# A change to a kernel

A Trainium2 kernel in raw Bass. Each change is traced through the code before it is run; then its result is given, and at the end why.

## The inputs

From the reference program:

~~~python
D_MODEL = 1024
BATCH = 1
SEQ = 256
DEPTH = 2
PLE_DIM = 256
N_EVEN = (DEPTH + 1) // 2
N_ODD = DEPTH // 2
SSD_HEADS = 16
SSD_HEAD_DIM = 64
SSD_INNER = SSD_HEADS * SSD_HEAD_DIM
SSD_GROUPS = 2
SSD_HPG = SSD_HEADS // SSD_GROUPS
SSD_STATE = 128
SSD_CONV = 4
SSD_CHUNK = 128
SSD_XBC = SSD_INNER + 2 * SSD_GROUPS * SSD_STATE
SC_DIM = 1024
SC_CONV = 3
MIX_IN = SSD_INNER + SSD_XBC + SSD_HEADS + 3 * SC_DIM
MIX_OUT = SSD_INNER + SC_DIM
ATTN_HEADS = 16
ATTN_KV_HEADS = 4
ATTN_GROUP = ATTN_HEADS // ATTN_KV_HEADS
ATTN_HEAD_DIM = 64
WINDOW = 128
ATTN_BLOCK = 128
QKV_DIM = (ATTN_HEADS + 2 * ATTN_KV_HEADS) * ATTN_HEAD_DIM
D_FF = ((8 * D_MODEL + 3 * 256 - 1) // (3 * 256)) * 256
ALPHA = (2 * DEPTH) ** 0.25
BETA = (8 * DEPTH) ** -0.25
LN_EPS = 1e-5
RMS_EPS = 1e-5
DEPTH_2 = 1
CHUNK = 64
D_MIX = D_MODEL
HEAD_DIM = 64
D_RWKV = D_MIX // 2
D_SB = D_MIX - D_RWKV
H_RWKV = D_RWKV // HEAD_DIM
H_SB = D_SB // HEAD_DIM
DECAY_LORA = 64
ICLR_LORA = 64
VRES_LORA = 32
def setup_inputs(seed=0):
    out = dict(first_inputs(seed))
    for name, value in second_inputs(seed + 1).items():
        if name != "x":
            out[name + "_2"] = value
    for name, value in third_inputs(seed + 2).items():
        if name != "x":
            out[name + "_3"] = value
    return out
def setup_inputs(seed=0):
    import zlib
    import numpy as np
    out = dict(_drawn_inputs(seed))
    spreads = {}
    factors = {'ssd_conv_b': 6.449,
     'ssd_d': 3.119,
     'ssd_norm_w': 8.0,
     'b_qkv': 5.614,
     'attn_sinks': 8.0,
     'b_o': 3.273,
     'b_ple_gate': 6.59,
     'norm1_g_2': 5.566,
     'norm2_g_2': 18.833,
     'decay_up_2': 4.528,
     'iclr_a0_2': 7.187,
     'k_k_2': 53.048,
     'k_a_2': 3.154,
     'lnx_w_2': 64.0,
     'lnx_b_2': 64.0,
     'q_norm_g_2': 33.081,
     'k_norm_g_2': 45.304,
     'sb_out_g_2': 54.048,
     'router_b_2': 53.896,
     'exp_b1_2': 41.088,
     'exp_b2_2': 64.0,
     'b_ada_3': 4.96,
     'g_pre_3': 3.423,
     'g_post_3': 37.76,
     'g_q_lat_3': 24.439,
     'g_kv_lat_3': 16.622,
     'b_merge_3': 64.0}
    for name, (base, spread) in spreads.items():
        noise = np.random.default_rng([zlib.crc32(name.encode()), seed]).standard_normal(out[name].shape)
        drawn = base * np.exp(spread * noise) if base else spread * noise
        out[name] = jnp.asarray(drawn.astype(out[name].dtype))
    for name, factor in factors.items():
        out[name] = (out[name] * factor).astype(out[name].dtype)
    return out
~~~

## The kernel

This version passes the check below. Parts that the changes do not touch are left out, as marked.

~~~python
import numpy as np
from contextlib import ExitStack
import concourse.bass as bass
from concourse import mybir
F32 = mybir.dt.float32
I32 = mybir.dt.int32
BF16 = mybir.dt.bfloat16
U32 = mybir.dt.uint32
ALU = mybir.AluOpType
ACT = mybir.ActivationFunctionType
AX = mybir.AxisListType.X
P = 128
TOK = 256
NB = TOK // P
D = 1024
DT = D // P
DEPTH = 2
PANEL = 256
KG = 8
RING = 6
SLOT = KG * PANEL
ALPHA = (2 * DEPTH) ** 0.25
# ... lines 23 to 27 left out
FF_T = D_FF // P
# ... lines 29 to 54 left out
    at, out = 0, {}
# ... lines 56 to 74 left out
        half = width // 2
# ... lines 76 to 109 left out
    def __init__(self, sem):
        self.sem, self.base, self.raised = sem, 0, 0
    def at(self, n):
        return self.base + n
# ... lines 114 to 118 left out
    def close(self, n):
        self.base += n
class Core:
# ... lines 122 to 128 left out
        self.ring = self.sb("ring", [P, RING, SLOT])
        self.ps = ctx.enter_context(nc.psum_tensor("ps", [P, 8, 512], F32))
        self.panel_loaded = [self.counter(f"panel_loaded{s}") for s in range(RING)]
        self.panel_used = self.counter("panel_used")
        self.first_done = self.counter("first_tile_done")
# ... lines 134 to 139 left out
        self.sem_f, self.sem_g, self.sem_h = self.counter("stage_aux"), self.counter("stage_aux2"), self.counter("stage_end")
        self.shared = [self.counter(f"layer_signal{i}") for i in range(64)]
# ... lines 142 to 145 left out
        self.stream, self.issued, self.used = panels_in_turn(STREAM_1), 0, 0
        self.turn = 0
    def sb(self, name, shape, dt=F32):
        return self.ctx.enter_context(self.nc.sbuf_tensor(name, shape, dt))
    def counter(self, name):
        return Signal(self.ctx.enter_context(self.nc.semaphore(name)))
    def v(self, name, i=0, parts=P):
        at, n = self.v_at[name]
        return self.vec[0:parts, at + i:at + i + 1]
    def vs(self, name):
        at, n = self.v_at[name]
        return self.vec[:, at:at + n]
    def m(self, name, i=0, w=None):
        at, n = self.m_at[name]
# ... lines 160 to 165 left out
    def link(self, which, eng):
        sig = self.chain[which]
        def link(ins):
            sig.base += 1
            ins.then_inc(sig.sem, 1)
            eng.wait_ge(sig.sem, sig.base)
        return link
def next_panel(core, pe):
    i = core.turn
    slot = i % RING
# ... lines 176 to 181 left out
        name, j, k0, kn = core.stream[i]
        slot = i % RING
# ... lines 184 to 188 left out
class NormTail:
    def __init__(self, core, out, src, gain, shift):
        self.core, self.out, self.src, self.gain, self.shift_of = core, out, src, gain, shift
        self.scaled, self.ready = core.sem_g, core.sem_h
    def sums(self, pe):
        pass
# ... lines 195 to 202 left out
    def shift(self, act):
        for k in range(DT):
            act.wait_ge(self.scaled.sem, self.scaled.at(k + 1))
            act.activation(self.out[:, k, :], self.out[:, k, :], ACT.Identity, bias=self.shift_of(k)).then_inc(self.ready.sem, 1)
    def wait(self, pe, k):
        pe.wait_ge(self.ready.sem, self.ready.at(k + 1))
    def close(self):
        self.scaled.close(DT)
        self.ready.close(DT)
    def run(self):
        with self.core.block() as block:
            @block.vector
            def _(dve):
                self.scale(dve)
            @block.scalar
            def _(act):
                self.shift(act)
        self.close()
class Woven:
    def __init__(self, programs):
        self.waiting = [[program, 0] for program in programs]
        self.slot = 0
    def advance(self):
        for entry in self.waiting:
            while entry[1] is not None and entry[1] <= self.slot:
                entry[1] = next(entry[0], None)
        self.slot += 1
    def rest(self):
        while any(entry[1] is not None for entry in self.waiting):
            self.advance()
class Weave:
    def __init__(self, pe=(), act=(), dve=(), pool=()):
# ... lines 235 to 241 stand in the diff
    sources, hooks = {p[0]: p[1] for p in parts}, {p[0]: p[2] for p in parts if len(p) > 2}
    mine = []
    i = core.used
    while i < len(core.stream) and (core.stream[i][0] in sources or core.stream[i][0].startswith("ada")):
# ... lines 246 to 248 left out
    own = [i for i in mine if core.stream[i][0] in sources]
    kt = {n: max([core.stream[i][2] + core.stream[i][3] for i in own if core.stream[i][0] == n]) for n in sources}
    pairs = list(dict.fromkeys(core.stream[i][0:2] for i in own))
    pair_of = {i: pairs.index(core.stream[i][0:2]) for i in own}
    last_panel = {pair_of[i]: i for i in own}
    assert len(tiles) == 2 * len(pairs), name
    order = {}
    counts = {"act": 0, "dve": 0}
    for i, t in enumerate(tiles):
# ... lines 258 to 268 stand in the diff
            issue_panels(core, sp, mine[-1] + 1 + RING)
            if sync_work is not None:
                sync_work(sp)
        @block.tensor
        def _(pe):
            woven = weave.on("pe", pe)
            if source is not None:
                source.sums(pe)
            for i in own:
                panel, j, k0, kn = core.stream[i]
                turn, w = next_panel(core, pe)
# ... lines 280 to 295 stand in the diff
                    elif last:
                        mm.then_inc(core.first_done.sem, 1)
                    if last:
                        woven.advance()
            woven.rest()
            assert core.turn > mine[-1]
        def evacuations(eng, which):
# ... lines 303 to 314 stand in the diff
            woven.rest()
        @block.scalar
        def _(act):
            if act_work is not None:
# ... lines 319 to 324 left out
        def _(dve):
# ... lines 326 to 328 left out
            if head is not None:
                head(dve, core.link("dve", dve))
            evacuations(dve, "dve")
        @block.gpsimd
# ... lines 333 to 345 stand in the diff
        for _ in program(eng):
            slot += 1
            yield slot
    return run
def bcast(ap, shape):
    return ap.to_broadcast(shape)
def copy_tiles(core, dst, eng="act", func=None, bias=None, scale=1.0):
    def take(m):
# ... lines 354 to 359 left out
class Loaded:
    def __init__(self, sig):
        self.sig = sig
    def wait(self, pe, k):
        if k == 0:
            pe.wait_ge(self.sig.sem, self.sig.at(16))
    def sums(self, pe):
        pass
# ... lines 368 to 375 left out
    def close(self):
        pass
class RmsNorm(NormTail):
    def __init__(self, core, out, g, scale, shift):
        gs = core.gain
        super().__init__(core, out, core.x, lambda k: gs[:, k:k + 1], lambda k: shift[:, k:k + 1])
        self.g, self.one_less = g, scale
        self.squared, self.var, self.rooted, self.summed, self.inverse = core.sem_a, core.sem_b, core.sem_c, core.sem_d, core.sem_e
    def sums(self, pe):
        core = self.core
# ... lines 386 to 390 left out
        core = self.core
# ... lines 392 to 397 left out
        core = self.core
# ... lines 399 to 404 left out
    def close(self):
        super().close()
        self.squared.close(DT)
        for sig in (self.var, self.rooted, self.summed, self.inverse):
            sig.close(1)
def ssd_layer(core, run, s):
    nc, ps = core.nc, core.ps
    ident = core.m("ident")
    def sb(name, shape):
        return s.enter_context(nc.sbuf_tensor(name, shape, F32))
# ... lines 415 to 420 left out
    parts, part_of = (s.enter_context(nc.sbuf_tensor(name, [3 * 32, w], BF16)) for name, w in (("acs_parts", TOK), ("acs_select", 32)))
# ... lines 422 to 432 left out
    def conv(link, dve, dst, src, w, n, bias=None):
# ... lines 434 to 441 left out
    tiles = []
    for t in range(XBC_T):
        def take(e, p_, t=t):
            if t >= 2:
                e.wait_ge(conv_done.sem, conv_done.at(t - 1))
            return e.activation(xbp[:, t % 2, 4:4 + TOK], p_, ACT.Copy)
# ... lines 448 to 453 left out
        def take(e, p_, t=t):
            e.wait_ge(core.act_evac.sem, core.act_evac.at(C0 + t + 1))
            return e.tensor_tensor(scp[:, t, 4:4 + TOK], scp[:, t, 4:4 + TOK], p_, ALU.mult)
        def after(e, link, wait_tile, t=t):
# ... lines 458 to 461 left out
        def take(e, p_, t=t):
            return e.tensor_tensor(y_sc[:, t, :], y_sc[:, t, :], p_, ALU.mult)
# ... lines 464 to 486 left out
        link = core.link("act", act)
# ... lines 488 to 508 left out
        link(dve.scalar_tensor_tensor(out=dt[:, :], in0=dt[:, :], scalar=0.0, in1=ab[:, :], op0=ALU.max, op1=ALU.add))
# ... lines 510 to 517 left out
        def turn_x(c):
            for t in range(DT):
                mm = pe.transpose(ps[:, 6 + t // 4, (t % 4) * P:(t % 4) * P + P], xbc[:, t, c * P:c * P + P], ident)
            mm.then_inc(x_turned.sem, 1)
# ... lines 522 to 540 left out
        for _ in range(14):
# ... lines 542 to 545 left out
        for n, src in enumerate([dt[:, 0:P], dt[:, P:2 * P], acs[:, 0:P], acs[:, P:2 * P], dte[:, :]]):
# ... lines 547 to 585 left out
        for _ in range(6):
# ... lines 587 to 589 left out
        for _ in range(6):
            yield
        for part in range(3):
# ... lines 593 to 603 left out
        for _ in range(FIRST - 15):
# ... lines 605 to 627 left out
        link = core.link("dve", dve)
        for _ in range(13):
# ... lines 630 to 638 left out
        for _ in range(2):
# ... lines 640 to 718 left out
    def close():
        for sig, n in ((acs_split, 1), (x_loaded, 16), (dtw_loaded, 16), (vec_loaded, 16), (mat_loaded, 16), (core.sem_e, 1)):
            sig.close(n)
        for sig, n in zip(core.shared, (1, 1, 1, XBC_T, 3, 1, 1, NB, NB, 1, 1, 1, 1, 1, *(SSD_HEADS,) * 5, DT, DT, DT, 1, 1, 1, DT, 1, 1)):
            sig.close(n)
    programs = ((step_sums, stepped(tensor)), (steps, conditions, stepped(scalar)), (stepped(vector),), (stepped(gpsimd),),
# ... lines 725 to 736 stand in the diff
        sig = self.sem[name]
        eng.wait_ge(sig.sem, sig.at(self.n * self.each[name] + i))
    def inc(self, name):
        return self.sem[name].sem, 1
    def hook(self, pe, k):
        self.wait(pe, "ready", k + 1)
# ... lines 743 to 752 stand in the diff
        self.wait(pe, "x_added_up", 1)
        pe.matmul(ps[:, 4, 0:TOK], ones, self.run.offset[:, :], start=True, stop=True).then_inc(*self.inc("csummed"))
# ... lines 755 to 767 left out
    def scalar(self, act):
        core, x, sq = self.core, self.core.x, self.run.sq
# ... lines 770 to 780 left out
        for k in range(DT):
            self.wait(act, "scaled", k + 1)
            act.activation(x[:, k, :], x[:, k, :], ACT.Identity, bias=self.b(k)).then_inc(*self.inc("ready"))
    def vector(self, dve):
        core, ps, x, run, rstd = self.core, self.core.ps, self.core.x, self.run, self.core.rstd
        link = core.link("dve", dve)
# ... lines 787 to 803 left out
        link(dve.scalar_tensor_tensor(out=late, in0=late, scalar=self.alpha, in1=across(run.shift, 2), op0=ALU.mult, op1=ALU.add))
# ... lines 805 to 815 left out
        link(dve.scalar_tensor_tensor(out=run.shift[:, :], in0=run.offset[:, :], scalar=-1.0, in1=run.offset[:, :], op0=ALU.mult,
                                      op1=ALU.mult))
# ... lines 818 to 837 left out
    def __init__(self, core, run, first):
        self.core, self.run, self.first = core, run, first
        self.squared, self.var, self.rooted, self.summed, self.inverse = core.sem_a, core.sem_b, core.sem_c, core.sem_d, core.sem_e
    def tensor(self, pe):
        core = self.core
# ... lines 843 to 857 left out
        core = self.core
# ... lines 859 to 865 left out
    def close(self):
        self.squared.close(DT)
        for sig in (self.var, self.rooted, self.summed, self.inverse):
            sig.close(1)
ADA_BANK = 3
class Modulations:
    def __init__(self, core, run):
        self.core, self.run = core, run
        self.rows_ready, self.folded = core.shared[40:42]
        self.last = {name: max(i for i, p in enumerate(core.stream) if p[0] == name) for name in ("ada2", "ada3")}
    def step(self, pe):
        core = self.core
        i, w = next_panel(core, pe)
        name, j = core.stream[i][0:2]
        which = 0 if name == "ada2" else 1
# ... lines 881 to 889 left out
        for _ in range(n):
            self.step(pe)
    def finish(self, n, name, out, bias, slot):
        core, ps, rows = self.core, self.core.ps, self.run.rows
        half = out.shape[-1] // 2
# ... lines 895 to 913 left out
    def __init__(self, core, signals, prob, pt, st, mask):
        self.core, self.prob, self.pt, self.st, self.mask = core, prob, pt, st, mask
        names = ("scored", "largest", "shifted", "exped", "summed_up", "inverted", "normed", "turned", "copied", "weighed", "stored")
        self.sem = dict(zip(names, signals))
    def wait(self, eng, name, n):
        eng.wait_ge(self.sem[name].sem, self.sem[name].at(n))
    def inc(self, name):
        return self.sem[name].sem, 1
    def close(self, pairs):
        for name, sig in self.sem.items():
            sig.close(2 * pairs if name in ("scored", "largest") else pairs)
    def scores(self, pe, p):
        ps, S, W = self.core.ps, self.SCORE_AT, self.W
# ... lines 927 to 939 left out
        ps, ident = self.core.ps, self.core.m("ident")
# ... lines 941 to 949 left out
        ps, pt, T, W = self.core.ps, self.pt, self.TURN_AT, self.W
# ... lines 951 to 1009 left out
class WindowAttention(PairedAttention):
    def __init__(self, core, run):
        super().__init__(core, core.shared[42:53], run.prob, run.att_pt, run.st, "band")
        self.run = run
        self.v_turned, self.v_copied = core.shared[53:55]
# ... lines 1015 to 1031 left out
    def keep(self, dve, p, out):
        return dve.tensor_copy(self.run.o[:, p, :].rearrange("p (b n) -> p b n", n=P), out)
    def hook(self, pe, k):
        self.wait(pe, "stored", k + 1)
    def tensor(self, pe):
        ps, fill = self.core.ps, self.run.modulations.fill
# ... lines 1038 to 1072 left out
    def vector(self, dve):
        core = self.core
# ... lines 1075 to 1079 left out
        for p in range(8):
# ... lines 1081 to 1085 left out
            if p == 3:
                dve.wait_ge(core.panel_used.sem, core.panel_used.at(self.run.last_qkv + 1))
# ... lines 1088 to 1095 left out
BIAS_PARTS, N_BIAS = 3, 3 * D
class BiasParts:
    def __init__(self, core, s, bias):
        self.core, self.bias = core, bias
        self.rest = s.enter_context(core.nc.sbuf_tensor("bias_rest", [BIAS_PARTS * N_EXPERTS, N_BIAS], F32))
        self.loaded, self.cast, self.left = core.shared[58:61]
    def scalar(self, act):
        E, bias, rest = N_EXPERTS, self.bias, self.rest
        yield UP0
        for i in range(BIAS_PARTS):
            act.dma_start(rest[i * E:(i + 1) * E, :], self.core.a["eb"]).then_inc(self.loaded.sem, 16)
        yield UP0 + 9
        act.wait_ge(self.loaded.sem, self.loaded.at(16 * BIAS_PARTS))
        act.activation(bias[:, :], rest[:, :], ACT.Copy).then_inc(self.cast.sem, 1)
        yield UP0 + 15
        act.wait_ge(self.left.sem, self.left.at(1))
        act.activation(bias[E:2 * E, :], rest[E:2 * E, :], ACT.Copy)
        yield UP0 + 17
        act.activation(bias[2 * E:, :], rest[2 * E:, :], ACT.Copy).then_inc(self.cast.sem, 1)
# ... lines 1115 to 1127 stand in the diff
WOUT0 = 44
UP0, DN0, PG0, PP0, QKV0, WO0 = 52, 96, 104, 112, 120, 132
UP1, DN1, PG1, PP1, END_A = 140, 184, 192, 200, 208
class FirstRun:
    def __init__(self, core, s):
        def sb(name, shape):
            return s.enter_context(core.nc.sbuf_tensor(name, shape, F32))
        sizes = [("y_sc", 2048), ("z", 2048), ("xbc", 3072), ("scp", 2080), ("xdt", 2048), ("xde", 1024), ("hst", 1024), ("xbp", 520),
                 ("seg", 512), ("ex", 768), ("wl", 768)]
        at, total = offsets(sizes)
# ... lines 1138 to 1154 left out
        self.ffn_h, self.gate, self.qkv, self.o = (view(n, "p (t n) -> p t n", n=TOK) for n in ("ffn_h", "gate", "qkv", "o"))
# ... lines 1156 to 1162 left out
        core.cond = sb("cond", [P, 2, DT, 63])
# ... lines 1164 to 1167 left out
    tiles = []
    for j in range(FF_T):
        def gate(e, ps, j=j):
            return e.activation(h[:, j, :], ps, ACT.Silu)
        def up(e, ps, j=j):
# ... lines 1173 to 1176 left out
def embedding_tiles(core, run, layer, first):
    gate, x = run.gate, core.x
    tiles = [("act", copy_tiles(core, lambda m: gate[:, m, :], func=ACT.Sigmoid, bias=lambda m: core.v("b_ple", layer * DT + m))(m), None)
             for m in range(DT)]
    for m in range(DT):
        def take(e, ps, m=m):
            core.wait_tile(e, first + m)
            return e.tensor_tensor(gate[:, m, :], gate[:, m, :], ps, ALU.mult)
        def after(e, link, wait_tile, m=m):
# ... lines 1186 to 1189 left out
def first_block(core, bias):
    nc = core.nc
    with ExitStack() as s:
        run = FirstRun(core, s)
        parts_of_bias = BiasParts(core, s, bias)
# ... lines 1195 to 1204 stand in the diff
            return ("act", lambda e, p: e.activation(run.qkv[:, m, :], p, ACT.Identity, bias=core.v("b_qkv", m)), None)
        def attended(m):
            which, add, _ = norms[2].tile(m)
            def take(e, p):
                e.wait_ge(run.residual_ready.sem, run.residual_ready.at(m + 1))
                return add(e, p)
            return (which, take, None)
        tiles = ssd_tiles + [norms[0].tile(m) for m in range(DT)]
# ... lines 1213 to 1237 left out
        parts = [("w_in", x_of), ("w_out", lambda k: y_sc[:, k, :] if k < DT else xd[:, k - DT, :], mixed),
                 ("ffn_up0", x_of, norms[0].hook), ("ffn_dn0", lambda k: run.ffn_h[:, k, :], hidden(UP0)),
                 ("ple_g0", x_of, norms[1].hook), ("ple_p0", lambda k: run.p_in[:, 0, k, :], embeddings),
# ... lines 1241 to 1255 stand in the diff
        for name, sig in norms[0].sem.items():
            sig.close(4 * norms[0].each[name])
        window.close(8)
        for sig, n in ((mods.rows_ready, 2), (mods.folded, 2), (window.v_turned, 1), (window.v_copied, 1), (run.residual_ready, DT),
                       (run.x_added, 2 * DT), (run.p_loaded, 16)):
            sig.close(n)
class Mixer2:
    def __init__(self, core, s, y):
# ... lines 1264 to 1269 left out
        at, total = offsets(sizes)
        arena = s.enter_context(nc.sbuf_tensor("mix2_arena", [P, total], F32))
        def view(name, pattern=None, first=0, length=None, **dims):
            lo = at[name][0] + first
            part = arena[:, lo:lo + (length or at[name][1] - first)]
            assert first + (length or 0) <= at[name][1] or name in ("xx", "scratch"), name
            return part if pattern is None else part.rearrange(pattern, **dims)
        tiles = dict(pattern="p (t n) -> p t n", n=TOK)
# ... lines 1278 to 1287 left out
        self.mm = view("mm", "p (n i j t) -> p n i j t", i=2, j=2, t=C)
# ... lines 1289 to 1296 left out
        self.y_sq = view("mm", first=0, length=1024, **tiles)
# ... lines 1298 to 1308 left out
    ps = core.ps
# ... lines 1310 to 1324 left out
    reused = core.shared[28:]
    sem = {n: reused[i] if i < len(reused) else core.counter("rwkv_" + n) for i, n in enumerate(names)}
    b2.rwkv_signals, b2.y_done = sem.values(), sem["y_done"]
    b2.rounds_copied = sem["copied"]
    def wait(eng, name, n):
        eng.wait_ge(sem[name].sem, sem[name].at(n))
# ... lines 1331 to 1524 left out
        for half in range(2):
# ... lines 1526 to 1621 left out
        for slot in range(18, 30):
# ... lines 1623 to 1647 left out
        link = core.link("dve", dve)
        both = core.m("lt64", 0, 2 * C)
# ... lines 1650 to 1756 left out
        def advance(c):
            wait(dve, "stepped", c + 1)
            new = ps[:, STEP_BANK[c], TOK:2 * TOK].rearrange("p (t v) -> p t v", v=HD)
            dve.tensor_tensor(st[:, c + 1], new, bcast(fac[:, :, c:c + 1], [P, T4, HD]), ALU.mult).then_inc(*inc("state_ready"))
# ... lines 1761 to 1764 left out
        def halves_of(t, half):
            return t.rearrange("p t (b a n) -> p t b a n", a=2, n=C)[:, :, :, half]
# ... lines 1767 to 1783 left out
        for half in range(2):
# ... lines 1785 to 1791 left out
        sums = ps[:, 4:6, :].rearrange("p a (b n) -> p (a b) n", n=TOK)
# ... lines 1793 to 1822 left out
    ps, ident = core.ps, core.m("ident")
# ... lines 1824 to 1833 left out
    sem = dict(zip(names, core.shared))
    b2.qk_var, opened = core.shared[len(names):len(names) + 2]
    def wait(eng, name, n):
        eng.wait_ge(sem[name].sem, sem[name].at(n))
# ... lines 1838 to 1912 left out
        for i, (src, last) in enumerate(((q, K0), (k, V0))):
# ... lines 1914 to 1946 left out
        link = core.link("dve", dve)
# ... lines 1948 to 2008 left out
        norm = NormTail(core, b2.h, core.x, lambda k: core.gain[:, k:k + 1], lambda k: shift1[:, k:k + 1])
# ... lines 2010 to 2013 left out
        tiles = [("act", copy_tiles(core, lambda m: b2.z[:, m, 1:])(m), None) for m in range(C_RWKV_T)]
# ... lines 2015 to 2021 left out
class OutputHalves:
    BANK = 4
    def __init__(self, core, y):
        self.core, self.y = core, y
        self.views = []
# ... lines 2027 to 2067 left out
def second_block(core, bias):
# ... lines 2069 to 2071 left out
    with ExitStack() as s:
# ... lines 2073 to 2075 left out
        rw = s.enter_context(nc.sbuf_tensor("router_w", [P, DT, N_EXPERTS], F32))
# ... lines 2077 to 2079 left out
class ClosingNorm:
    ORDER, BANK = (0, 1, 4, 5, 2, 3, 6, 7), 0
    def __init__(self, core, sq):
        self.core, self.sq = core, sq
        self.squared, self.var, self.rooted, self.summed, self.inverse, self.kept = (
            core.sem_a, core.sem_b, core.sem_c, core.sem_d, core.sem_e, core.sem_f)
# ... lines 2086 to 2118 left out
    def __init__(self, sig, eng, u, per_turn):
        self.sig, self.eng, self.u, self.per_turn, self.n = sig, eng, u, per_turn, 0
# ... lines 2121 to 2126 left out
def mixture_of_experts(core, h, norm, bias, ring, rw):
    nc, ps = core.nc, core.ps
    E, S = N_EXPERTS, UNIT
    X = UNITS - E
    ident = core.m("ident")
    with ExitStack() as s:
        def sb(name, shape, dt=F32):
            return s.enter_context(nc.sbuf_tensor("moe_" + name, shape, dt))
# ... lines 2135 to 2179 left out
        def copy_gathered(act, n):
            act.wait_ge(gathered.sem, gathered.at(n))
            act.activation(xt[:, :], ps[:, 6, :], ACT.Copy).then_inc(xt_ready.sem, 1)
        def copy_turned(act, n):
            act.wait_ge(xt_turned.sem, xt_turned.at(n))
            act.activation(xg[:, :, :, :].rearrange("p c a s -> p (c a s)"), ps[:, 7, :], ACT.Copy).then_inc(xg_ready.sem, 1)
        def scatter(pe, u):
            pe.wait_ge(copied.sem, copied.at(u))
# ... lines 2188 to 2195 left out
        def add(dve, u):
            for n, (q, i) in enumerate(((0, 0), (0, 1), (1, 0), (1, 1))):
                part = acc[:, 4 * i + 2 * q:4 * i + 2 * q + 2, :]
# ... lines 2199 to 2201 left out
        with ExitStack() as s2:
            def sb2(name, shape, dt=F32):
                return s2.enter_context(nc.sbuf_tensor("route_" + name, shape, dt))
# ... lines 2205 to 2208 left out
            ecol, onehot = sb2("ecol", [3 * E, 2]), sb2("onehot", [3 * E, X])
            cf = sb2("cf", [1, 2, 3, E])
# ... lines 2211 to 2219 stand in the diff
                    pool.memset(acc[:, :, :], 0.0)
                    pool.memset(ytok[:, :], 0.0)
                    pool.memset(selt[:, :], 0.0).then_inc(cleared.sem, 1)
                @block.tensor
                def _(pe):
# ... lines 2225 to 2231 left out
                    for k in range(DT):
                        norm.wait(pe, k)
# ... lines 2234 to 2236 left out
                        if k % 4 == 3:
                            mm.then_inc(turned.sem, 1)
# ... lines 2239 to 2257 left out
                    mm.then_inc(turned_cols.sem, 1)
                    turn_gathered(pe, 1)
                    pe.wait_ge(hot.sem, hot.at(1))
# ... lines 2261 to 2542 left out
        def sb(name, shape, dt=F32):
            return s.enter_context(core.nc.sbuf_tensor("third_" + name, shape, dt))
# ... lines 2545 to 2571 left out
    def wait(eng, name, n):
        eng.wait_ge(sem[name].sem, sem[name].at(n))
# ... lines 2574 to 2678 left out
    def close():
        for name, n in zip(names, (1, 1, 1, 1, 1, 3, 1, 1, MLA_ROPES + MB_ROPES, MLA_ROPES + MB_ROPES, MLA_ROPES + MB_ROPES, DT, 4, 4, 1)):
            sem[name].close(n)
# ... lines 2682 to 2705 left out
    def wait(eng, name, n):
        eng.wait_ge(sem[name].sem, sem[name].at(n))
# ... lines 2708 to 2819 left out
    def close():
        for name in names:
            sem[name].close(2 * PAIRS if name == "scored" else PAIRS)
# ... lines 2823 to 2875 left out
            def take(e, p):
                return e.scalar_tensor_tensor(out=gated, in0=gated, scalar=1.0, in1=p, op0=ALU.add, op1=ALU.mult)
# ... lines 2878 to 2882 left out
            def take(e, p):
                e.activation(b3.out_sq[:, m, :], p, ACT.Square, scale=0.5).then_inc(core.sem_a.sem, 1)
                return e.activation(out[:, m, :], p, ACT.Copy, scale=b3.gg[:, m:m + 1])
# ... lines 2886 to 2894 left out
        def wait(eng, name, n):
            eng.wait_ge(b3.sem[name].sem, b3.sem[name].at(n))
# ... lines 2897 to 2922 left out
def blocks_kernel(nc, a):
    with ExitStack() as ctx:
        core = Core(nc, a, ctx)
        with ExitStack() as s:
            bias = s.enter_context(nc.sbuf_tensor("bias_parts", [BIAS_PARTS * N_EXPERTS, N_BIAS], BF16))
# ... lines 2928 to 2951 left out
def layout(i):
# ... lines 2953 to 3015 left out
    a["w_out3"] = panels(f["w_out_3"][0])
    a["positions"] = np.ascontiguousarray(np.broadcast_to(f["positions_3"].astype(np.int32).reshape(1, TOK), (P, TOK)))
    return a
# ... lines 3019 to 3025 stand in the diff
    a["out"] = nc.dram_tensor("out_dram", (P, DT, TOK), F32, kind="ExternalOutput").ap()
    blocks_kernel(nc, a)
    r = run_bass_kernel_spmd(nc, [{f"{n}_dram": v for n, v in arrays.items()}], core_ids=[0])
    out = r.results[0]["out_dram"]
    return np.ascontiguousarray(out.transpose(2, 1, 0)).reshape(1, TOK, D)
~~~

## The check

Each version is built for the chip and then run in the instruction-level simulator with its race detector on. The run must end, and the outputs must be finite and agree with the reference within bounds. A version can fail by a data race, a semaphore race, a deadlock, NaN or inf, wrong values, a read of memory that it has not written, or a refusal by the build. The simulator fills memory that was never written with NaN and refuses most reads of bytes that still belong to an earlier tile.

## Change 1, to the kernel above

~~~diff
--- before.py
+++ after.py
@@ -235,7 +235,7 @@
         self.programs = {"pe": pe, "act": act, "dve": dve, "pool": pool}
     def on(self, which, eng):
         return Woven([program(eng) for program in self.programs[which]])
-def linear(core, name, src, tiles, head=None, act_work=None, pool_work=None, source=None, sync_work=None, weave=None, banks=4):
+def linear(core, name, src, tiles, head=None, act_work=None, pool_work=None, source=None, sync_work=None, weave=None, banks=4, seven=None):
     nc = core.nc
     weave = weave or Weave()
     parts = [(name, src)] if src is not None else name
@@ -258,11 +258,28 @@
         counts[t[0]] += 1
         order[i] = (t[0], counts[t[0]])
     evac = {"act": core.act_evac, "dve": core.dve_evac}
-    BANKS = banks
+    fast = [seven is not None and seven.takes(n, j) for n, j in pairs]
+    fast_panels = [i for i in own if fast[pair_of[i]]]
+    units = [(q, i) for q in range(len(pairs)) for i in own if pair_of[i] == q and (fast[q] or i == last_panel[q])]
+    unit_of = {i: n for n, (_, i) in enumerate(units)}
+    bank_of, reused, user = {}, {}, {}
+    for n, (q, i) in enumerate(units):
+        for c in range(2):
+            bank = seven.SETS[n % 2][c] if seven is not None and pairs[q][0] in seven.names else (2 * q + c) % banks
+            bank_of[n, c], reused[n, c] = bank, user.get(bank)
+            user[bank] = (n, c)
     def wait_tile(eng, i):
         which, n = order[i]
         eng.wait_ge(evac[which].sem, evac[which].at(n))
     core.wait_tile = wait_tile
+    def wait_bank(pe, n, c):
+        if reused[n, c] is not None:
+            n, c = reused[n, c]
+            q, i = units[n]
+            if fast[q]:
+                pe.wait_ge(seven.combined.sem, seven.combined.at(fast_panels.index(i) + 1))
+            else:
+                wait_tile(pe, 2 * q + c)
     with core.block() as block:
         @block.sync
         def _(sp):
@@ -280,16 +297,36 @@
                 assert turn == i, (turn, i)
                 last = k0 + kn == kt[panel]
                 hook = hooks.get(panel) if j == 0 else None
-                for c in range(2):
-                    t = 2 * pair_of[i] + c
-                    if k0 == 0 and t >= BANKS:
-                        wait_tile(pe, t - BANKS)
+                q = pair_of[i]
+                n = unit_of[i if fast[q] else last_panel[q]]
+                if fast[q]:
+                    wait_bank(pe, n, 0)
+                    wait_bank(pe, n, 1)
+                    half, f = kn // 2, fast_panels.index(i)
+                    for product in seven.ORDER:
+                        bank, at = bank_of[n, seven.PLACE[product][0]], seven.PLACE[product][1] * P
+                        seven.wait(pe, product, f, panel, j, k0)
+                        for p in range(half):
+                            if hook is not None and product in (1, 2):
+                                hook(pe, k0 + p + (product - 1) * half)
+                            mm = pe.matmul(core.ps[:, bank, at:at + P], seven.weight(w, f, half, product, p),
+                                           seven.moving(panel, sources[panel], k0, half, product, p), start=(p == 0), stop=(p == half - 1))
+                        if product == 6:
+                            mm.then_inc(core.first_done.sem, 1)
+                    mm.then_inc(core.panel_used.sem, 1)
+                    if last:
+                        woven.advance()
+                        woven.advance()
+                for c in range(0 if fast[q] else 2):
+                    t = 2 * q + c
+                    if k0 == 0:
+                        wait_bank(pe, n, c)
                     for k in range(kn):
                         if source is not None and i == mine[0] and c == 0:
                             source.wait(pe, k)
                         if hook is not None and c == 0:
                             hook(pe, k0 + k)
-                        mm = pe.matmul(core.ps[:, t % BANKS, 0:TOK], w[:, k * PANEL + c * P:k * PANEL + c * P + P],
+                        mm = pe.matmul(core.ps[:, bank_of[n, c], 0:TOK], w[:, k * PANEL + c * P:k * PANEL + c * P + P],
                                        sources[panel](k0 + k), start=(k0 + k == 0), stop=(k0 + k == kt[panel] - 1))
                     if c == 1:
                         mm.then_inc(core.panel_used.sem, 1)
@@ -303,12 +340,37 @@
             link = core.link(which, eng)
             woven = weave.on(which, eng)
             for i, (e, take, after) in enumerate(tiles):
+                q, c = i // 2, i % 2
+                n = unit_of[last_panel[q]]
+                if fast[q] and c == 0:
+                    for panel in [panel for panel in own if pair_of[panel] == q]:
+                        f, u = fast_panels.index(panel), unit_of[panel]
+                        if which == "act":
+                            eng.wait_ge(core.first_done.sem, core.first_done.at(u + 1))
+                            seven.copy_first(eng, f, core.ps[:, bank_of[u, 0], 0:P])
+                            continue
+                        if f >= 2:
+                            older = fast_panels[f - 2]
+                            for t in (2 * pair_of[older], 2 * pair_of[older] + 1):
+                                if older == last_panel[pair_of[older]] and order[t][0] == "act":
+                                    wait_tile(eng, t)
+                        seven.combine_first(eng, link, f, core.ps[:, bank_of[u, 0], :])
+                        eng.wait_ge(core.panel_used.sem, core.panel_used.at(panel + 1))
+                        seven.combine_rest(eng, f, core.ps[:, bank_of[u, 1], :])
+                        if panel != last_panel[q]:
+                            seven.keep(eng, link, f, core.stream[panel])
                 if e == which:
-                    if i % 2 == 0:
-                        eng.wait_ge(core.first_done.sem, core.first_done.at(i // 2 + 1))
+                    if fast[q]:
+                        f = fast_panels.index(last_panel[q])
+                        eng.wait_ge(seven.combined.sem, seven.combined.at(f + 1))
+                        part = seven.tile(f, c)
                     else:
-                        eng.wait_ge(core.panel_used.sem, core.panel_used.at(last_panel[i // 2] + 1))
-                    take(eng, core.ps[:, i % BANKS, 0:TOK]).then_inc(evac[which].sem, 1)
+                        if c == 0:
+                            eng.wait_ge(core.first_done.sem, core.first_done.at(n + 1))
+                        else:
+                            eng.wait_ge(core.panel_used.sem, core.panel_used.at(last_panel[q] + 1))
+                        part = core.ps[:, bank_of[n, c], 0:TOK]
+                    take(eng, part).then_inc(evac[which].sem, 1)
                     if after is not None:
                         after(eng, link, wait_tile)
                 woven.advance()
@@ -333,13 +395,111 @@
         def _(pool):
             if pool_work is not None:
                 pool_work(pool)
-            weave.on("pool", pool).rest()
+            woven = weave.on("pool", pool)
+            if seven is not None:
+                for q in range(len(pairs)):
+                    for f, i in enumerate(fast_panels):
+                        if pair_of[i] == q:
+                            seven.sums(pool, f, i, fast_panels)
+                    woven.advance()
+                    woven.advance()
+            woven.rest()
     core.used = mine[-1] + 1
     if source is not None:
         source.close()
-    core.first_done.close(len(tiles) // 2)
+    core.first_done.close(len(units))
     core.act_evac.close(counts["act"])
     core.dve_evac.close(counts["dve"])
+    if seven is not None:
+        seven.close(len(fast_panels))
+class SevenProducts:
+    ORDER = (1, 5, 7, 6, 2, 3, 4)
+    PLACE = {1: (0, 0), 6: (0, 1), 5: (0, 2), 7: (0, 3), 2: (1, 0), 3: (1, 1), 4: (1, 2)}
+    SETS = ((0, 1), (2, 6))
+    BUFFERS = 2
+    SUMMED = {5: 1, 7: 2, 6: 3, 3: 4}
+    TURNED = {5: 1, 7: 2, 6: 3, 4: 4}
+    def __init__(self, core, s, parts, signals):
+        def sb(name, shape):
+            return s.enter_context(core.nc.sbuf_tensor("seven_" + name, shape, F32))
+        self.core, self.names, self.groups = core, tuple(parts), {}
+        self.first_pair, self.moving_of, self.keepers = {}, {}, {}
+        for name, (first, moving, keeper, groups) in parts.items():
+            self.first_pair[name], self.moving_of[name], self.keepers[name] = first, moving, keeper
+            for k0, n in groups.items():
+                self.groups[name, k0] = n
+        self.weights = sb("weights", [P, self.BUFFERS, 3, KG // 2, P])
+        self.stage, self.part = sb("stage", [P, 2, 2 * TOK]), sb("part", [P, 3 * P])
+        self.second = sb("second", [P, P])
+        self.summed, self.turned, self.copied, self.combined = signals
+    def takes(self, name, j):
+        return name in self.first_pair and j >= self.first_pair[name]
+    def tile(self, n, c):
+        return self.stage[:, n % 2, c * TOK:c * TOK + TOK]
+    def wait(self, pe, product, f, name, j, k0):
+        if product in self.SUMMED:
+            pe.wait_ge(self.summed.sem, self.summed.at(4 * f + self.SUMMED[product]))
+        if product in self.TURNED and j == self.first_pair[name]:
+            pe.wait_ge(self.turned.sem, self.turned.at(4 * self.groups[name, k0] + self.TURNED[product]))
+    def weight(self, w, f, half, product, p):
+        tile = {1: (p, 0), 2: (half + p, 0), 4: (half + p, 1), 7: (p, 1)}.get(product)
+        if tile is None:
+            return self.weights[:, f % self.BUFFERS, {5: 0, 6: 1, 3: 2}[product], p, :]
+        at = tile[0] * PANEL + tile[1] * P
+        return w[:, at:at + P]
+    def moving(self, name, source, k0, half, product, p):
+        if product in self.TURNED:
+            return self.moving_of[name](product, k0, p)
+        k, b = {1: (p, 0), 2: (half + p, 0), 3: (half + p, 1)}[product]
+        return source(k0 + k)[:, b * P:b * P + P]
+    def sums(self, pool, f, i, fast_panels):
+        core, summed = self.core, self.summed
+        slot, kn = i % RING, core.stream[i][3]
+        pool.wait_ge(core.panel_loaded[slot].sem, core.panel_loaded[slot].at(16 * (i // RING + 1)))
+        if f >= self.BUFFERS:
+            pool.wait_ge(core.panel_used.sem, core.panel_used.at(fast_panels[f - self.BUFFERS] + 1))
+        w = core.ring[:, slot, 0:kn * PANEL].rearrange("p (h k c n) -> p h k c n", h=2, c=2, n=P)
+        a11, a12, a21, a22 = w[:, 0, :, 0, :], w[:, 1, :, 0, :], w[:, 0, :, 1, :], w[:, 1, :, 1, :]
+        s1, s2, s4 = (self.weights[:, f % self.BUFFERS, n, 0:kn // 2, :] for n in range(3))
+        pool.tensor_tensor(s1, a21, a22, ALU.add).then_inc(summed.sem, 1)
+        pool.tensor_tensor(a21, a11, a21, ALU.subtract).then_inc(summed.sem, 1)
+        pool.wait_ge(summed.sem, summed.at(4 * f + 1))
+        pool.tensor_tensor(s2, s1, a11, ALU.subtract).then_inc(summed.sem, 1)
+        pool.wait_ge(summed.sem, summed.at(4 * f + 3))
+        pool.tensor_tensor(s4, a12, s2, ALU.subtract).then_inc(summed.sem, 1)
+    def turn(self, dve, n, upper, lower, t1, t2, t3, t4):
+        turned = self.turned
+        b11, b12, b21, b22 = upper[:, :, 0:P], upper[:, :, P:TOK], lower[:, :, 0:P], lower[:, :, P:TOK]
+        dve.tensor_tensor(t1, b12, b11, ALU.subtract).then_inc(turned.sem, 1)
+        dve.tensor_tensor(t3, b22, b12, ALU.subtract).then_inc(turned.sem, 1)
+        dve.wait_ge(turned.sem, turned.at(4 * n + 1))
+        dve.tensor_tensor(t2, b22, t1, ALU.subtract).then_inc(turned.sem, 1)
+        dve.wait_ge(turned.sem, turned.at(4 * n + 3))
+        dve.tensor_tensor(t4, b21, t2, ALU.subtract).then_inc(turned.sem, 1)
+    def copy_first(self, act, n, one):
+        if n >= 1:
+            act.wait_ge(self.combined.sem, self.combined.at(n))
+        act.activation(self.part[:, 0:P], one, ACT.Copy).then_inc(self.copied.sem, 1)
+    def combine_first(self, dve, link, n, one):
+        part = self.part
+        dve.wait_ge(self.copied.sem, self.copied.at(n + 1))
+        link(dve.tensor_tensor(self.second[:, :], part[:, 0:P], one[:, P:2 * P], ALU.add))
+        link(dve.tensor_tensor(halves_of(part[:, P:3 * P]), bcast(self.second[:, :].unsqueeze(1), [P, 2, P]), halves_of(one[:, 2 * P:4 * P]),
+                               ALU.add))
+        dve.tensor_tensor(self.stage[:, n % 2, 3 * P:], part[:, 2 * P:3 * P], one[:, 2 * P:3 * P], ALU.add)
+    def combine_rest(self, dve, n, two):
+        dve.tensor_tensor(self.stage[:, n % 2, 0:3 * P], self.part[:, :], two[:, 0:3 * P], ALU.add).then_inc(self.combined.sem, 1)
+    def keep(self, dve, link, n, panel):
+        name, j, k0, _ = panel
+        dve.wait_ge(self.combined.sem, self.combined.at(n + 1))
+        link(self.keepers[name](dve, j, k0, self.stage[:, n % 2, :].rearrange("p (t n) -> p t n", n=TOK)))
+    def close(self, panels):
+        self.summed.close(4 * panels)
+        self.turned.close(4 * len(self.groups))
+        self.copied.close(panels)
+        self.combined.close(panels)
+def halves_of(ap):
+    return ap.rearrange("p (a n) -> p a n", n=P)
 def stepped(program):
     def run(eng):
         slot = 0
@@ -725,12 +885,13 @@
                 decays_and_convolutions, clear_conditions)
     return tiles, programs, (y_sc, xd), xd_ready, loads, close
 class LayerNorm:
-    def __init__(self, core, run, n, g, b, first, alpha, fill):
+    def __init__(self, core, run, n, g, b, first, alpha, split, fill):
         self.core, self.run, self.n, self.first, self.alpha, self.fill = core, run, n, first, alpha, fill
         self.g, self.b = g, b
         names = ("csummed", "centered", "squared", "mean", "power", "offset", "var", "rooted", "inverse", "moved", "scaled", "ready",
                  "x_added_up", "squares_added_up")
         self.sem = dict(zip(names, (*core.shared[28:40], *core.shared[61:63])))
+        self.split = split
         self.each = dict(csummed=1, centered=2, squared=4, mean=1, power=1, offset=1, var=1, rooted=1, inverse=1, moved=1, scaled=DT, ready=DT, x_added_up=2,
                          squares_added_up=1)
     def wait(self, eng, name, i):
@@ -743,10 +904,15 @@
     def tile(self, m):
         def take(e, p):
             x = self.core.x[:, m, :]
-            if m < 6 and self.alpha != 1.0:
+            if m < 6 and self.alpha != 1.0 and not self.split:
                 return e.scalar_tensor_tensor(out=x, in0=x, scalar=self.alpha, in1=p, op0=ALU.mult, op1=ALU.add)
             return e.tensor_tensor(x, x, p, ALU.add)
         return ("dve", take, None)
+    def keep(self, dve, j, k0, part):
+        x = self.core.x[:, 2 * j:2 * j + 2, :]
+        if k0 == 0 and j < 3:
+            return dve.scalar_tensor_tensor(out=x, in0=x, scalar=self.alpha, in1=part, op0=ALU.mult, op1=ALU.add)
+        return dve.tensor_tensor(x, x, part, ALU.add)
     def tensor(self, pe):
         core, ps, x, sq, ones = self.core, self.core.ps, self.core.x, self.run.sq, self.core.m("ones")
         yield self.first + 5
@@ -1115,13 +1281,14 @@
         yield UP0 + 23
         act.wait_ge(self.left.sem, self.left.at(2))
         act.activation(bias[2 * E:, :], rest[2 * E:, :], ACT.Copy)
-    def gpsimd(self, pool):
+    def vector(self, dve):
         E, bias, rest = N_EXPERTS, self.bias, self.rest
-        yield UP0
-        pool.wait_ge(self.cast.sem, self.cast.at(1))
-        pool.tensor_tensor(rest[:, :], rest[:, :], bias[:, :], ALU.subtract).then_inc(self.left.sem, 1)
-        pool.wait_ge(self.cast.sem, self.cast.at(2))
-        pool.tensor_tensor(rest[2 * E:, :], rest[2 * E:, :], bias[2 * E:, :], ALU.subtract).then_inc(self.left.sem, 1)
+        yield UP0 + 10
+        dve.wait_ge(self.cast.sem, self.cast.at(1))
+        dve.tensor_tensor(rest[:, :], rest[:, :], bias[:, :], ALU.subtract).then_inc(self.left.sem, 1)
+        yield UP0 + 18
+        dve.wait_ge(self.cast.sem, self.cast.at(2))
+        dve.tensor_tensor(rest[2 * E:, :], rest[2 * E:, :], bias[2 * E:, :], ALU.subtract).then_inc(self.left.sem, 1)
     def close(self):
         for sig, n in ((self.loaded, 16 * BIAS_PARTS), (self.cast, 2), (self.left, 2)):
             sig.close(n)
@@ -1195,10 +1362,10 @@
         run.modulations = mods = Modulations(core, run)
         ssd_tiles, ssd, (y_sc, xd), xd_ready, loads, ssd_close = ssd_layer(core, run, s)
         norms = [LayerNorm(core, run, n, (lambda k, l=l, g=g: core.v(g, l * DT + k)), (lambda k, l=l, b=b: core.v(b, l * DT + k)), first,
-                           alpha, mods.fill)
-                 for n, (g, b, l, first, alpha) in enumerate((
-                     ("ln_mix_g", "ln_mix_b", 0, WOUT0, ALPHA), ("ln_ffn_g", "ln_ffn_b", 0, DN0, ALPHA),
-                     ("ln_mix_g", "ln_mix_b", 1, WO0, 1.0), ("ln_ffn_g", "ln_ffn_b", 1, DN1, ALPHA)))]
+                           alpha, split, mods.fill)
+                 for n, (g, b, l, first, alpha, split) in enumerate((
+                     ("ln_mix_g", "ln_mix_b", 0, WOUT0, ALPHA, False), ("ln_ffn_g", "ln_ffn_b", 0, DN0, ALPHA, True),
+                     ("ln_mix_g", "ln_mix_b", 1, WO0, 1.0, False), ("ln_ffn_g", "ln_ffn_b", 1, DN1, ALPHA, True)))]
         window = WindowAttention(core, run)
         qkv_bias = [8, 9, 10, 11, 0, 1, 2, 3, 4, 5, 6, 7]
         def qkv_tile(m):
@@ -1241,15 +1408,45 @@
                  ("qkv", x_of, x_added), ("w_o", lambda k: run.o[:, k, :], window.hook),
                  ("ffn_up1", x_of, norms[2].hook), ("ffn_dn1", lambda k: run.ffn_h[:, k, :], hidden(UP1)),
                  ("ple_g1", x_of, norms[3].hook), ("ple_p1", lambda k: run.p_in[:, 1, k, :], embeddings)]
+        x_turned, h_turned = (s.enter_context(nc.sbuf_tensor("seven_" + n, [P, c, w, P], F32)) for n, c, w in (
+            ("x_turned", 4, DT // 2), ("h_turned", 3, FF_T // 2)))
+        def turned_x(product, k0, p):
+            return x_turned[:, {5: 0, 7: 1, 6: 2, 4: 3}[product], p, :]
+        def turned_h(product, k0, p):
+            if product == 7:
+                return run.ffn_h[:, k0 + p, P:TOK]
+            return h_turned[:, {5: 0, 6: 1, 4: 2}[product], k0 // 2 + p, :]
+        parts_fast = {}
+        for n, name in enumerate(("ffn_up0", "ffn_dn0", "ffn_up1", "ffn_dn1")):
+            parts_fast[name] = (1, turned_x, None, {0: 4 * (n // 2)}) if n % 2 == 0 else (
+                0, turned_h, norms[n].keep, {k0: 4 * (n // 2) + 1 + k0 // KG for k0 in range(0, FF_T, KG)})
+        seven = SevenProducts(core, s, parts_fast, [core.counter("seven_" + n) for n in ("summed", "turned", "copied", "combined")])
+        def turn_x(layer, first, norm):
+            def program(dve):
+                yield first - 1
+                norm.wait(dve, "ready", DT)
+                seven.turn(dve, 4 * layer, core.x[:, 0:4, :], core.x[:, 4:8, :], *(x_turned[:, i, :, :] for i in (0, 2, 1, 3)))
+            return program
+        def turn_h(layer, first):
+            def program(dve):
+                for n, k0 in enumerate(range(0, FF_T, KG)):
+                    half = min(KG, FF_T - k0) // 2
+                    yield first + 2 * (k0 + 2 * half) - 1
+                    core.wait_tile(dve, first + 2 * (k0 + 2 * half) - 1)
+                    upper, lower = run.ffn_h[:, k0:k0 + half, :], run.ffn_h[:, k0 + half:k0 + 2 * half, :]
+                    t1, t2, t4 = (h_turned[:, i, k0 // 2:k0 // 2 + half, :] for i in range(3))
+                    seven.turn(dve, 4 * layer + 1 + n, upper, lower, t1, t2, upper[:, :, P:TOK], t4)
+            return program
+        turns = [turn_x(0, UP0, norms[0]), turn_h(0, UP0), turn_x(1, UP1, norms[2]), turn_h(1, UP1)]
         finishes = [mods.finish(0, "ada2", core.mod2, core.vs("ada_b_2"), WO0 + 1), mods.finish(1, "ada3", core.mod3, core.vs("b_ada_3"), PG1 + 1)]
         leading = LeadingNorm(core, run, PP1)
         pe_ssd, act_ssd, dve_ssd, pool_ssd, head, clear = ssd
         linear(core, parts, None, tiles, head=head, act_work=more_loads, pool_work=clear, banks=3,
-               source=Loaded(core.sem_f),
+               source=Loaded(core.sem_f), seven=seven,
                weave=Weave((*pe_ssd, *(n.tensor for n in norms), window.tensor, modulation_rest, *(f[0] for f in finishes), leading.tensor),
                            (*act_ssd, *(n.scalar for n in norms), parts_of_bias.scalar, window.scalar, leading.scalar),
-                           (*dve_ssd, *(n.vector for n in norms), window.vector, *(f[1] for f in finishes), leading.vector),
-                           (*pool_ssd, norms[0].gpsimd, parts_of_bias.gpsimd, *(n.gpsimd for n in norms[1:]))))
+                           (*dve_ssd, *(n.vector for n in norms), *turns, parts_of_bias.vector, window.vector, *(f[1] for f in finishes), leading.vector),
+                           (*pool_ssd, *(n.gpsimd for n in norms))))
         ssd_close()
         parts_of_bias.close()
         leading.close()
@@ -2211,9 +2408,9 @@
             rt, gt = sb2("rt", [E, TOK]), sb2("gt", [E, TOK])
             row = sb2("row", [1, MAX_UNITS + 2])
             (cleared, turned, copied_ht, shifted, exped, members, ranked, columns, turned_cols, hot, summed) = (
-                core.counter("route_" + n) for n in (
+                core.shared[26 + i] for i, n in enumerate((
                     "cleared", "turned", "copied", "shifted", "exped", "members", "ranked", "columns",
-                    "turned_cols", "hot", "summed"))
+                    "turned_cols", "hot", "summed")))
             with core.block() as block:
                 @block.gpsimd
                 def _(pool):
@@ -3019,7 +3216,7 @@
 def kernel(**inputs):
     import concourse.bacc as bacc
     from concourse.bass_utils import run_bass_kernel_spmd
-    nc = bacc.Bacc("TRN2", target_bir_lowering=False, num_devices=1)
+    nc = bacc.Bacc("TRN2", target_bir_lowering=False, num_devices=1, dynamic_dma_scratch_size=1024)
     arrays = layout(inputs)
     a = {n: nc.dram_tensor(f"{n}_dram", v.shape, mybir.dt.from_np(v.dtype), kind="ExternalInput").ap()
          for n, v in arrays.items()}
~~~

### Trace

1. Hunks in order.
 - `linear` gains `seven`.
 - Banks become a per-unit table (`units`, `bank_of`, `reused`), with `wait_bank`.
 - The PE loop gets a seven-product path, and the evacuation loop gets copy and combine steps.
 - The pool stream gets `seven.sums` between `woven.advance()` calls. `first_done` closes by units.
 - `SevenProducts` adds buffers `weights`, `stage`, `part`, `second` and four semaphores.
 - `LayerNorm` gets `split` and `keep`.
 - `BiasParts.gpsimd` becomes `vector`.
 - `first_block` adds `x_turned`, `h_turned`, `turns` and the group table.
 - The router's eleven counters become `core.shared[26..36]`.
 - The DMA scratch becomes 1024.

2. Are the algebra and the operands right? `sums` forms S1=a21+a22, S3=a11-a21 (over a21), S2=S1-a11 and S4=a12-S2. `turn` forms T1=b12-b11, T3=b22-b12, T2=b22-T1 and b21-T2. Product 4 therefore has flipped sign, and `combine_rest` adds it. `second` = M1+M6. `part` becomes M1, second+M5, second+M7. `stage` gets M1+M2, second+M5+M3, second+M7+M4 and second+M7+M5, which are C11, C12, C21 and C22 in tile-major order. `weight` picks the raw a11, a12, a22, the overwritten a21 for 7, and buffers 0, 1, 2 for S1, S2, S4. Closed.

3. Are the turned indices consistent? `turn_x` passes slices (0,2,1,3) as t1,t2,t3,t4, and `turned_x` reads 5:0, 7:1, 6:2, 4:3. In `turn_h`, t3 is the upper half's columns P:TOK, which product 7 reads. T1 reads b12 before T3 replaces it, and later products need only b11, b21 and b22. Groups number 0, 1–3, 4, 5–7, and `close` takes 4*8=32. FF_T is 2816/128=22, so panels have kn 8, 8, 6 and halves 4, 4, 3. The last `h_turned` index is 8+2=10 of 11.

4. Can PE read a ring panel while Pool rewrites a21? Product 1 reads a11 only; 5 waits 4f+1, 7 waits 4f+2, 6 waits 4f+3, 3 waits 4f+4. The Pool increments come in that order. S2 waits 4f+1 and S4 waits 4f+3, so the Pool results read back are gated by semaphores. Could the next DMA land on a21 early? `panel_used` rises on product 4's last matmul, after PE has waited for 4f+4. `weights` buffer f%2 is guarded by `panel_used.at(fast_panels[f-2]+1)`. Closed.

5. PSUM banks. A fast unit puts 1, 6, 5, 7 in columns 0–511 of its first bank, finished when `first_done` rises at product 6; 2, 3, 4 go in its second. Each product's `start` clears written bits of the whole bank, but the earlier products there are already complete, and the Trainium skill's PSUM page says that data stays. Could ACT and DVE read one bank together? DVE waits `copied.at(n+1)` before touching the first bank. Could PE write too soon? Both banks wait `combined.at(f+1)`, raised by `combine_rest`, the last reader. Unfused pairs wait their tile through `wait_bank`. With `seven=None` the formula reduces to t%banks.

6. Bank 6 is new to `linear`. `ps[:, 4, 0:TOK]` serves the norm and ADA_BANK is 3; the norm's other banks are in lines left out, so no conflict is shown. Attention's use of 6 is ordered by `window.hook` waiting `stored`.

7. `stage` and `part` reuse. For f>=2 DVE waits the ACT tile of panel f-2; its own earlier reads of DVE tiles are covered by the `link` waits in `combine_first`. ACT rewrites `part[:,0:P]` after `combined.at(n)`. The stage column 3P write has no increment, but `combine_rest` follows on the strict-FIFO DVE queue and carries `combined`. Dependent reads of `second` and `part` go through `link`. Each tensor_tensor has one PSUM operand, so it is legal for VectorE. Pool operands are all SBUF.

8. Does the split addition count alpha once? For j<3, k0=0 multiplies x by alpha; k0=8 adds, and the last panel goes through `take`, which with `split` only adds. For j=3 `keep` only adds, matching m>=6 in the original, where `late` is scaled elsewhere. Its slot is unprinted, but the original take of m=6 also came at tile first+6, and `keep` for q=3 runs in that iteration, after slot first+5. Closed.

9. Cycles between engines. DVE at slot 51 runs `turn_x`, waiting `ready` for norm 0; norms stand before `turns` in the list. PE's tile 52 also needs `ready` through its hook, so that norm must already be issued by then. ACT cannot need DVE's tile 52 or later there. `turn_h` at slots 67, 83, 95 waits DVE's own tile just evacuated. PE advances twice after a fast pair, so slots first+4 and first+5 run before pair 3, as before. ACT at UP0+15 waits `left` from DVE at UP0+10, which waits the cast of ACT at UP0+9; UP0+17, 18, 23 follow likewise. No cycle.

10. Can Pool stall before sums that PE needs? Sums for pair q precede slots 2q and 2q+1. A norm's Pool work at slot first+7 needs DVE tiles through pair 3, whose sums are issued. If a Pool program yielded early and waited late, pair 1 of ffn_dn would starve; those yields are left out. The one such program printed, `BiasParts.gpsimd`, has been moved to DVE with split yields, removing that case.

11. BiasParts on DVE: rest[2E:] is rewritten after `cast` 2, which ACT raises after its last reads. The own-result dependency passes through `left` and `cast`. Closed.

12. Router signals on shared[26..36]: `.at` uses each base. ssd closes 28 signals, and the norms close 28–39. Whether later users of these find the base advanced depends on a close in lines left out; nothing printed shows it missing. This remains a risk.

13. Space: weights 12288, stage 4096, part 1536, second 512, x_turned 8192, h_turned 16896, in all 43520 bytes per partition, partly offset by about 15 KiB of scratch. The full total cannot be formed. The smaller scratch matters only to DMAs of the Pool queue; none is printed, and the printed bias load is from ACT.

14. The forecast is a pass. The riskiest new access is Pool's in-place a21 write in the ring, closed by `seven.wait` for 7 and by `panel_used` after product 4. The remaining doubts are the unseen closing of the shared router signals, unseen Pool yields, bank 6 and the space total; none is shown to fail.

Verdict before the run: it passes the check (chance of passing: 70 in 100).

### Result

The version passed the check. It also gave the right result on a Trainium2 chip.

## Why change 1 passed

A near version failed with a data race:

~~~text
PsumBankConflict: PSUM bank conflict (core 0): DVE READ(ps) and the earlier PE WRITE(ps) both use PSUM bank 6, partitions 0-31, and nothing orders them: the earlier instruction is PE instruction #679 and engine DVE is only synchronized with PE instructions through #671.
Prior Instruction I-1249 :  PE Matmult out=[dt.float32@ps_set+3456:[[4096, 128], [1, 128]]] in=[dt.float32@seven_x_turned_set+1920:[[2048, 128], [1, 128]], dt.float32@ring_set+1920:[[12288, 128], [1, 128]]] start_tensor_calc=False stop_tensor_calc=True tile_size=(128, 128) tile_position=(0, 0)  update:S[panel_used]++1
[cut]
~~~

From that version to this one (the hunks that bear on the fault; 4 others are left out):

~~~diff
--- before.py
+++ after.py
@@ -355,5 +355,5 @@
                                 if older == last_panel[pair_of[older]] and order[t][0] == "act":
                                     wait_tile(eng, t)
-                        seven.combine_first(eng, link, f, core.ps[:, bank_of[u, 0], :], core.ps[:, bank_of[u, 1], :])
+                        seven.combine_first(eng, link, f, core.ps[:, bank_of[u, 0], :])
                         eng.wait_ge(core.panel_used.sem, core.panel_used.at(panel + 1))
                         seven.combine_rest(eng, f, core.ps[:, bank_of[u, 1], :])
@@ -414,6 +414,6 @@
         seven.close(len(fast_panels))
 class SevenProducts:
-    ORDER = (1, 2, 5, 7, 6, 3, 4)
-    PLACE = {1: (0, 0), 2: (0, 1), 6: (0, 2), 5: (1, 0), 7: (1, 1), 3: (1, 2), 4: (1, 3)}
+    ORDER = (1, 5, 7, 6, 2, 3, 4)
+    PLACE = {1: (0, 0), 6: (0, 1), 5: (0, 2), 7: (0, 3), 2: (1, 0), 3: (1, 1), 4: (1, 2)}
     SETS = ((0, 1), (2, 6))
     BUFFERS = 2
@@ -479,19 +479,18 @@
     def copy_first(self, act, n, one):
         if n >= 1:
-            act.wait_ge(self.combined.sem, self.combined.at(2 * n - 1))
-        act.activation(self.first[:, :], one, ACT.Copy).then_inc(self.copied.sem, 1)
-    def combine_first(self, dve, link, n, one, two):
-        out = self.stage[:, n % 2, 0:TOK]
+            act.wait_ge(self.combined.sem, self.combined.at(n))
+        act.activation(self.part[:, 0:P], one, ACT.Copy).then_inc(self.copied.sem, 1)
+    def combine_first(self, dve, link, n, one):
+        part = self.part
         dve.wait_ge(self.copied.sem, self.copied.at(n + 1))
-        link(dve.tensor_tensor(halves_of(out), bcast(self.first[:, :].unsqueeze(1), [P, 2, P]), halves_of(one[:, P:3 * P]), ALU.add))
-        link(dve.tensor_tensor(halves_of(self.part[:, :]), bcast(out[:, P:TOK].unsqueeze(1), [P, 2, P]), halves_of(two[:, 0:TOK]),
+        link(dve.tensor_tensor(self.second[:, :], part[:, 0:P], one[:, P:2 * P], ALU.add))
+        link(dve.tensor_tensor(halves_of(part[:, P:3 * P]), bcast(self.second[:, :].unsqueeze(1), [P, 2, P]), halves_of(one[:, 2 * P:4 * P]),
                                ALU.add))
+        dve.tensor_tensor(self.stage[:, n % 2, 3 * P:], part[:, 2 * P:3 * P], one[:, 2 * P:3 * P], ALU.add)
     def combine_rest(self, dve, n, two):
-        out, part = self.stage[:, n % 2, :], self.part[:, :]
-        dve.tensor_tensor(out[:, P:3 * P], part, two[:, TOK:2 * TOK], ALU.add).then_inc(self.combined.sem, 1)
-        dve.tensor_tensor(out[:, 3 * P:], part[:, P:TOK], two[:, 0:P], ALU.add).then_inc(self.combined.sem, 1)
+        dve.tensor_tensor(self.stage[:, n % 2, 0:3 * P], self.part[:, :], two[:, 0:3 * P], ALU.add).then_inc(self.combined.sem, 1)
     def keep(self, dve, link, n, panel):
         name, j, k0, _ = panel
-        dve.wait_ge(self.combined.sem, self.combined.at(2 * n + 2))
+        dve.wait_ge(self.combined.sem, self.combined.at(n + 1))
         link(self.keepers[name](dve, j, k0, self.stage[:, n % 2, :].rearrange("p (t n) -> p t n", n=TOK)))
     def close(self, panels):
~~~

The easiest place to break is the second bank of a fast unit. PE still writes it after `first_done`, which rises on product 6 and reaches DVE through `copied`.

Here `ORDER = (1, 5, 7, 6, 2, 3, 4)` and `PLACE` put 1, 6, 5 and 7 in the first bank, so that bank is complete at `first_done`. `combine_first` reads only it. Products 2, 3 and 4 fill the second bank, which only `combine_rest` reads, after `panel_used.at(panel + 1)`.

The near version kept 5, 7, 3 and 4 in the second bank, with 3 and 4 issued after product 6. Its `combine_first` read `two[:, 0:TOK]` before the `panel_used` wait. The message names PE #679 at `ps` offset 3456, which is 6*512 + 384: product 4's place (1, 3). Its moving operand `x_turned` + 1920 is index 3, p=3, the last of product 4. DVE was synchronized through #671, eight matmuls earlier: likely product 6's last, since 3 and 4 take four each.

Disjoint columns do not help: the message's rule, and the Trainium skill's PSUM page, go by bank and quadrant. The near version on the chip: not run.

The trace in hindsight. Step 5 decided it: the first bank is "finished when `first_done` rises at product 6" and DVE waits `copied`. Step 5 does not quote the `panel_used` wait before `combine_rest`, the line that protects the second bank.

Step 11 is false in "which ACT raises after its last reads": ACT reads `rest[2E:, :]` again at UP0 + 23, ordered by `left.at(2)`.

Steps 6, 10 and 12 rested on left-out lines (other users of bank 6, the Pool yields, closes of the shared signals). The result settles these for the checker, along with the space total of step 13; the chip run gave right results.

To carry over. When a change splits products over two PSUM banks and signals partway through, list which products are still to be written after the signal, and check that every read before the final signal touches only the bank already complete, or that PE waits for the read before it writes that bank again, by bank and quadrant and not by column.
